# A change to a kernel

A Trainium2 kernel in raw Bass. Each change is traced through the code before it is run; then its result is given, and at the end why.

## The inputs

From the reference program:

~~~python
D_MODEL = 1024
BATCH = 1
SEQ = 512
DEPTH = 1
SSM_WIDTH = 512
SSM_GROUP = 16
SSM_GROUPS = SSM_WIDTH // SSM_GROUP
SSM_STATE = 64
DT_MIN = 1e-3
DT_MAX = 1e-1
N_HEADS = 8
HEAD_DIM = 64
ATTN_WIDTH = N_HEADS * HEAD_DIM
IDX_HEADS = 8
IDX_DIM = 64
TOPK_MAX = 256
Q_BLOCK = 128
N_EXPERTS = 64
TOP_K = 8
N_GROUPS = 8
TOPK_GROUPS = 4
EXPERT_DIM = 256
SHARED_DIM = 256
ROUTED_SCALE = 2.5
DISPATCH_BLOCK = 128
EPS = 1e-6
IN_SPLIT_SIZES = (SSM_WIDTH, ATTN_WIDTH, HEAD_DIM, HEAD_DIM, IDX_HEADS * IDX_DIM, IDX_DIM, IDX_HEADS, D_MODEL, D_MODEL)
IN_WIDTH = SSM_WIDTH + ATTN_WIDTH + 2 * HEAD_DIM + IDX_HEADS * IDX_DIM + IDX_DIM + IDX_HEADS + 2 * D_MODEL
kernel_name = "hybrid_s5_dsa_moe_adaln_block"
~~~

The reference program's inputs, by name, type and shape:

~~~text
x: float32 [1, 512, 1024]
c: float32 [1, 1024]
w_ada: float32 [1, 1024, 6144]
b_ada: float32 [1, 6144]
norm1_g: float32 [1, 1024]
w_in: float32 [1, 1024, 3784]
ssm_lambda_re: float32 [1, 32, 64]
ssm_lambda_im: float32 [1, 32, 64]
ssm_log_dt: float32 [1, 32]
ssm_b_re: float32 [1, 32, 64, 16]
ssm_b_im: float32 [1, 32, 64, 16]
ssm_c_re: float32 [1, 32, 16, 64]
ssm_c_im: float32 [1, 32, 16, 64]
ssm_d: float32 [1, 512]
ssm_w_glu: float32 [1, 512, 512]
ssm_b_glu: float32 [1, 512]
w_proj_ssm: float32 [1, 512, 1024]
w_proj_attn: float32 [1, 512, 1024]
w_out: float32 [1, 1024, 1024]
norm2_g: float32 [1, 1024]
w_router: float32 [1, 1024, 64]
router_bias: float32 [1, 64]
w_exp_gate: float32 [1, 64, 1024, 256]
w_exp_up: float32 [1, 64, 1024, 256]
w_exp_down: float32 [1, 64, 256, 1024]
w_sh_gate: float32 [1, 1024, 256]
w_sh_up: float32 [1, 1024, 256]
w_sh_down: float32 [1, 256, 1024]
norm_f_g: float32 [1024]
~~~

## The kernel

This version passes the check below. Parts that the changes do not touch are left out, as marked.

~~~python
import math
from contextlib import ExitStack
import concourse.bass as bass
from concourse import mybir
F32 = mybir.dt.float32
I32 = mybir.dt.int32
BF16 = mybir.dt.bfloat16
ALU = mybir.AluOpType
ACT = mybir.ActivationFunctionType
AX = mybir.AxisListType
P = 128
SEQ, DM = 512, 1024
TT, KD = SEQ // P, DM // P
# ... lines 14 to 24 left out
MASKED, TAKEN, LIM = -1.0e30, -3.0e38, -2.0e38
# ... lines 26 to 45 left out
def passes_in_order():
# ... lines 47 to 49 left out
    for kind in ORDER_OF_PASSES:
# ... lines 51 to 58 left out
        elif kind == "H":
# ... lines 60 to 77 left out
    column = {r: c for c, r in enumerate(ranks)}
# ... lines 79 to 84 left out
LOAD_OF = {j: n for n, j in enumerate(LOADS)}
FIRST_PASS, LAST_PASS = {}, {}
for _p, _units in enumerate(PASSES):
# ... lines 88 to 101 left out
BLOCK = {g: n for n, g in enumerate((i, s) for i in range(TT) for s in range(i + 1))}
def groups_in_order():
# ... lines 104 to 129 left out
    o += [(n, d) for d in range(4) for n in ("pa", "ps")]
    o += [("ga", d) for d in range(4, 8)]
    o += [(n, d) for d in range(4, 8) for n in ("pa", "ps")]
# ... lines 133 to 137 left out
BY_VECTOR = {"idx", "cT", "K", "mod", "ada", "v1", "v2", "lg", "xT", "lt", "ps", "pa", "out", "cn", "ids", "gP", "pos", "cnt"}
ORDER = {g: n for n, g in enumerate(groups_in_order())}
# ... lines 140 to 144 left out
def stream_items():
    o = [("A", n) for n in range(4)] + [("ssm", 0), ("misc", 0), ("qi", 0), ("gs", 0), ("q", 0), ("ga", 0), ("glu", 0), ("gs", 1)]
    o += [("pp", 0), ("pp", 1), ("ga", 1), ("out", 0), ("out", 1), ("sh", 0), ("shd", 0)]
    return o
ITEMS = {g: n for n, g in enumerate(stream_items())}
# ... lines 150 to 155 left out
LAST_USE.update({(_n, _h): (_n if _n != "pp" else "ps", 4 * _h + 3) for _n in ("gs", "ga", "pp") for _h in range(2)})
DMAS = {"misc": 3, "pp": 2, "sh": 2, ("A", 3): 2}
def a3(ap, n):
    return ap.rearrange("p (a b) -> p a b", a=n)
def build(nc, a, out):
    U2D = nc.dram_tensor("u2_rows", (SEQ, DM), F32, kind="Internal").ap()
    YD = nc.dram_tensor("expert_rows", (SEQ * EK, DM), F32, kind="Internal").ap()
    OVD = nc.dram_tensor("more_blocks", (MAXOV + 1, 4), I32, kind="Internal").ap()
    UD = nc.dram_tensor("u_ssm_rows", (SEQ, SW), F32, kind="Internal").ap()
    MODD = nc.dram_tensor("modulation_rows", (2, 2 * DM), F32, kind="Internal").ap()
    ctx = ExitStack()
    with ctx:
        def sb(name, shape, dt=F32):
            return ctx.enter_context(nc.sbuf_tensor(name, shape, dt))
# ... lines 170 to 172 left out
        H = sb("H", [P, TT, DM])
        ADA = sb("ADA", [P, 7 * DM])
        GATE2 = ADA[:, 6 * DM:7 * DM]
        uTs = sb("uTs", [P, KD * SEQ])
        uT = a3(uTs[:, :], KD)
        XT = sb("XT", [P, TT * DM])
# ... lines 179 to 181 left out
        UB = sb("UB", [P, 4096])
        ut4 = a3(UB[:, :], TT)
# ... lines 184 to 186 left out
        apart = [ADA[:, 0:2048], XT[:, 2048:4096]]
        scT64 = ADA[0:NE, 1024:1536]
        u2t4 = a3(XT[:, :], TT)
        kT = sb("kT", [P, SEQ])
        kiT = sb("kiT", [P, SEQ])
        vw = sb("vw", [P, TT, 72])
        GB = sb("GB", [P, DM])
        ident = sb("ident", [P, P])
        ones = sb("ones", [P, P])
        lower = sb("lower", [P, P])
        iota = sb("iota", [P, SEQ + HALF])
        sm = sb("sm", [P, 432])
        csil, c_in = sm[:, 0:8], sm[:, 8:16]
        ssq, rstd = sm[:, 16:20], sm[:, 20:24]
# ... lines 201 to 206 stand in the diff
        minus = sm[0:4, 428:432]
        tokp, tokt = sm[:, 192:196], sm[:, 276:280]
        pp1 = sm[:, 197:198]
        top8 = sm[:, 200:208]
        dsk = sm[0:GH, 208:240]
        rank_of = sm[0:NE, 300:300 + NE]
        junk1, junkp = sm[:, 240:241], sm[:, 242:243]
        kd = sm[0:GH, 300:428]
        score = sb("score", [P, 1152])
        sc_of = {1: score[:, 0:256], 2: score[:, 256:640], 3: score[:, 640:1152]}
        K16s = ADA[:, 5 * DM:6 * DM]
        K16 = K16s[64:64 + GH, :]
        uperm = K16s[0:NC, :]
        lamn = K16s[0:G, 0:256]
# ... lines 221 to 227 left out
        BAb, W2b = [BA, GATE2], [W2, ADA[:, 3 * DM:4 * DM]]
# ... lines 229 to 233 left out
        Hw = H[:].rearrange("p t d -> p (t d)")
# ... lines 235 to 244 left out
        max_rows = [GB[:, 512 * n:512 * (n + 1)] for n in range(2)]
        yaT = a3(work[:, 4352:6400], 4)
        sab = a3(work[:, 6400:8448], 4)
        tmpv = work[:, 8448:8960]
        sgb2 = a3(work[:, 8960:11008], 4)
        part_of_w = [Hw[:, 0:2048], Hw[:, 2048:4096], work[:, 0:2048], work[:, 2048:4096]]
        mod_sum = XT[:, 2048:4096]
        tmp2 = ADA[:, 0:512]
        wshd = [[GB[:, 0:512], kiT[:, :]], [GB[:, 512:1024], score[:, 0:512]]]
        sgb = a3(ADA[:, 0:2048], 4)
        ps = [ctx.enter_context(nc.psum_tensor(f"ps{b}", [P, 512], F32)) for b in range(8)]
        S = {}
        for n in """x_in c_in norm_in lam_in ct_in bt_in dt_in dsk_in bglu_in bias_in consts
                c_silu dt_exp angles sines squares u_tile ada_sum ada_row mod_sum x_again ada_out ada_in pool_turn u_perm inverse root empties ov_em b_ok ba_ok ca_ok w2_ok phase_args phases zeros place_ok shd_in shd_done shd_out sums_ok scan_zero g1_in rstd_ok modulation u_ok_v u_ok_s gates_ok toeplitz
                u_rows u_chunks rotated relu_done causal dist max_zero minus_ok mask_ok prob av_done y_att y2_ok mixed h_out
                u2_tile u2_rows masks chosen ranked weighed ids_ok slots
# ... lines 261 to 267 stand in the diff
        gathered = [ctx.enter_context(nc.semaphore(f"gathered{n}")) for n in range(2)]
        b_in = [ctx.enter_context(nc.semaphore(f"b_in{n}")) for n in range(3)]
        mod_in = [ctx.enter_context(nc.semaphore(f"modulation_in{n}")) for n in range(4)]
        rows_in = [ctx.enter_context(nc.semaphore(f"rows_in{n}")) for n in range(SLOTS + 1)]
        s_in = [ctx.enter_context(nc.semaphore(f"stream_in{s}")) for s in range(APART + 1)]
        gu_in = [ctx.enter_context(nc.semaphore(f"expert_gate_up_in{s}")) for s in range(SLOTS)]
        dn_in = [ctx.enter_context(nc.semaphore(f"expert_down_in{s}")) for s in range(SLOTS)]
        def bank(g):
            return ps[ORDER[g] % NB]
        def done(eng, g):
            eng.wait_ge(S["group_done"], ORDER[g] + 1)
            return bank(g)
        def taken(eng, g):
            v, n = TAKEN_OUT[g]
            eng.wait_ge(S["out_vector" if v else "out_scalar"], n)
# ... lines 283 to 292 left out
        def unused(eng, g):
            if g[0] == "A":
# ... lines 295 to 319 left out
        tok8 = sm[:, 284:288]
        ids = kT[0:1, 256:256 + NE].bitcast(I32)
        part_row = [sm[:, 280 + n:281 + n] for n in range(2)]
        part_place = [sm[:, 288 + n:289 + n] for n in range(2)]
# ... lines 324 to 342 left out
        idf = scr[:, 1312:1376]
        gT = ADA[0:NE, 1024:1536]
        ovrow = kT[0:1, 0:4 * (MAXOV + 2)].bitcast(I32)
        ovi = kT[:, 320:324].bitcast(I32)
        assert (MAXOV + 1) % 8 == 0 and 4 * (MAXOV + 2) <= 256
        OVG = (MAXOV + 1) // 4
        shared = [scr[:, 512:1024], scr[:, 0:512]]
        tmpd = scr[:, 1376:1888]
        SHD = [(t, n) for n in range(2) for t in range(TT)]
        def added(eng, p):
            if p >= 0:
                eng.wait_ge(y_added[p % 2], 16 * (p // 2 + 1))
        token_rows = YD.rearrange("(t p k) d -> t p (k d)", p=P, k=EK)
        PAIR = 2 * DM
# ... lines 357 to 363 stand in the diff
        home_in = [h for n, r in enumerate(slots_by_end)
                   for h in ((gu_in[r], 32 * n_loads[r]), (dn_in[r], 16 * n_loads[r]), (rows_in[n], 0))] + [(rows_in[SLOTS], 0)]
        row_in = {g: home_in[n] for n, g in enumerate(read_order)}
        def rows_arrived(eng, t, q):
            sem, before = row_in[t, q]
            eng.wait_ge(sem, before + 16)
        FURTHER = slots_by_end[SLOTS - 2:]
        block = ctx.enter_context(nc.Block())
        def reduce_angle(E, link, ang, n, t):
            link(E.tensor_scalar(n, ang, 1.0 / TWO_PI, MAGIC, ALU.mult, ALU.add))
            link(E.tensor_scalar(n, n, MAGIC, None, ALU.subtract))
            for c in (C1, C2, C3):
                link(E.tensor_scalar(t, n, c, None, ALU.mult))
                link(E.tensor_tensor(ang, ang, t, ALU.subtract))
# ... lines 378 to 384 left out
        def _(sp):
            def load(g):
# ... lines 387 to 397 left out
                if k == "A":
# ... lines 399 to 409 left out
                elif k == "pp":
                    for j, w in enumerate(("w_proj_ssm", "w_proj_attn")):
# ... lines 412 to 415 left out
                elif k == "sh":
                    for j, w in enumerate(("w_sh_gate", "w_sh_up")):
# ... lines 418 to 420 left out
            def rows_of_part(part):
# ... lines 422 to 425 left out
                for half in range(2):
                    c0 = DM * (2 * part + half)
                    to = GATE2 if c0 == 5 * DM else ADA[:, c0:c0 + DM]
                    sp.dma_start(to, MODD[part - 1:part, DM * half:DM * (half + 1)].broadcast_to((P, DM))).then_inc(S["ada_in"], 16)
            def state_tables():
                for dst, pair in ((B1, ("ssm_b_re", "ssm_b_im")), (B2, ("ssm_b_im", "ssm_b_re"))):
                    for half, w in enumerate(pair):
                        sp.dma_start(a3(dst, G)[64 * half:64 * half + 64], a[w][0].rearrange("g p h -> p g h")).then_inc(S["bt_in"], 16)
                for j in range(4):
                    for n, pair in enumerate((("ssm_c_re", "ssm_c_im"), ("ssm_c_im", "ssm_c_re"))):
                        for half, w in enumerate(pair):
# ... lines 437 to 442 left out
            sp.dma_start(H[:], a["x"][0].rearrange("(t p) d -> p t d", p=P)).then_inc(S["x_in"], 16)
# ... lines 444 to 448 left out
            for n in range(4):
                load(("A", n))
# ... lines 451 to 532 left out
            with sp.Fori(0, 4) as ja:
                with sp.If(n_ov > ja * OVG):
                    with sp.Fori(0, OVG // 2) as jb:
                        jj = ja * (OVG // 2) + jb
                        for u in range(2):
                            j = jj * 2 + u
                            with sp.If(n_ov > j + 2):
                                sp.wait_ge(S["ov_y"], j + 3)
                                sp.wait_ge(S["ov_x"], j * 16 + 48)
                                further(j + 2, u)
            sp.wait_ge(S["ov_sum"], n_ov + 1)
            for n, (t, q) in enumerate(read_order):
# ... lines 545 to 549 left out
                if n == 3 * SLOTS:
                    sp.wait_ge(S["all_added"], 1)
                    sp.wait_ge(S["ov_xs"], 1)
                    sp.wait_ge(S["ov_xv"], 1)
                sp.dma_start(y_part[t, q], token_rows[t][:, PAIR * q:PAIR * (q + 1)]).then_inc(row_in[t, q][0], 16)
            for t in range(TT - 1):
                sp.wait_ge(S["final"], t + 1)
                sp.dma_start(out[0, P * t:P * (t + 1), :], H[:, t, :]).then_inc(S["out_done"], 16)
            for n in range(2):
                sp.wait_ge(S["last_half"], n + 1)
                c = slice(512 * n, 512 * (n + 1))
                sp.dma_start(out[0, P * (TT - 1):P * TT, c], H[:, TT - 1, c]).then_inc(S["out_done"], 16)
            sp.wait_ge(S["out_done"], 16 * (TT + 1))
        @block.gpsimd
        def _(pool):
            n_o = [0]
            E = nc.gpsimd
            def link(ins):
                n_o[0] += 1
                ins.then_inc(S["pool_o"], 1)
                pool.wait_ge(S["pool_o"], n_o[0])
# ... lines 571 to 578 left out
            link(E.memset(ident[:], 0.0))
            E.affine_select(out=lower[:], in_=ones[:], compare_op=ALU.is_gt, fill=0.0, base=0,
                            pattern=[[1, P]], channel_multiplier=-1)
            E.affine_select(out=ident[:], in_=ident[:], compare_op=ALU.not_equal, fill=1.0, base=0,
# ... lines 583 to 643 left out
            def s5_tables(q):
# ... lines 645 to 656 left out
                for lo, n in ((0, 4), (4, 4), (8, 1)):
                    tt(v4(T512[:, 0:QG * n * GH]), coef(Z, n, q), powers(AimS, lo, n, q))
                    last = E.tensor_tensor(v4(CA)[:, :, lo:lo + n], v4(CA)[:, :, lo:lo + n],
                                           v4(T512[:, 0:QG * n * GH]), ALU.subtract)
                    if lo < 8:
                        link(last)
                last.then_inc(S["ca_ok"], 1)
                pool.wait_ge(S["ca_ok"], q + 1)
                tt(v4(W2), coef(Z, 8, q), powers(Are, 1, 8, q))
                for lo in (0, 4):
                    tt(v4(T512), coef(X, 4, q), powers(AimS, lo + 1, 4, q))
                    last = E.tensor_tensor(v4(W2)[:, :, lo:lo + 4], v4(W2)[:, :, lo:lo + 4], v4(T512), ALU.add)
                    if lo == 0:
                        link(last)
                last.then_inc(S["w2_ok"], 1)
# ... lines 672 to 680 left out
            E.memset(GB[:], 0.0).then_inc(S["max_zero"], 1)
            for i in range(TT):
                last = E.iota(Mb[i], [[1, P * (i + 1)]], base=-P * i, channel_multiplier=-1,
                              allow_small_or_imprecise_dtypes=True)
                if i == 0:
                    link(last)
                    last = E.affine_select(out=Mb[0], in_=Mb[0], compare_op=ALU.is_ge, fill=MASKED, base=0,
                                           pattern=[[-1, P]], channel_multiplier=1)
                last.then_inc(S["dist"], 1)
# ... lines 690 to 694 left out
            for n, home in enumerate(MOD_HOME):
# ... lines 696 to 704 left out
                if n == 11:
                    pool.wait_ge(S["mod_sum"], 10)
                    pool.dma_start(H[:], a["x"][0].rearrange("(t p) d -> p t d", p=P)).then_inc(S["x_again"], 16)
# ... lines 708 to 743 left out
            for _ in range(2):
                pool.sem_inc(S["ov_y"], 1)
                pool.sem_inc(S["ov_yo"], 1)
# ... lines 747 to 749 left out
            for p in range(NP):
# ... lines 751 to 754 left out
                if p == NP - 2:
# ... lines 756 to 758 left out
                    pool.sem_inc(S["ov_sum"], 1)
# ... lines 760 to 771 left out
            for _ in range(2):
                pool.sem_inc(S["ov_go"], 1)
            with pool.Fori(0, 4) as ja:
                with pool.If(n_ov > ja * OVG):
                    with pool.Fori(0, OVG // 2) as jb:
                        jj = ja * (OVG // 2) + jb
                        for u in range(2):
                            j = jj * 2 + u
                            with pool.If(n_ov > j):
                                pool.wait_ge(S["ov_idx"], j + 2)
                                gather(1 - u, OC + 1 - u, S["ov_x"])
                                pool.wait_ge(S["ov_yo"], j * 2 + 4)
                                scatter(ye[u], AC + u, S["ov_add"])
                                pool.wait_ge(S["ov_add"], j * 16 + 16)
                                pool.sem_inc(S["ov_go"], 1)
# ... lines 787 to 793 stand in the diff
            for t in range(TT - 1):
                pool.wait_ge(S["fin_scaled"], t + 1)
                E.tensor_tensor(H[:, t], H[:, t], GB[:], ALU.mult).then_inc(S["final"], 1)
        @block.scalar
        def _(act):
            A = nc.scalar.activation
            n_o = [0]
            def link(ins):
                n_o[0] += 1
                ins.then_inc(S["scalar_o"], 1)
                act.wait_ge(S["scalar_o"], n_o[0])
            for j, w in enumerate(("ssm_lambda_re", "ssm_lambda_im")):
                for half in range(2):
                    act.dma_start(lamn[:, P * j + 64 * half:P * j + 64 * half + 64], a[w][0]).then_inc(S["lam_in"], 16)
            act.dma_start(dtb, a["ssm_log_dt"][0:1, :].broadcast_to((P, G))).then_inc(S["dt_in"], 16)
# ... lines 809 to 811 left out
            A(csil, c_in, ACT.Silu).then_inc(S["c_silu"], 1)
            act.wait_ge(S["dt_in"], 16)
            A(dtb, dtb, ACT.Exp).then_inc(S["dt_exp"], 1)
            takes(A(lam, done(act, ("lam", 0))[:, 0:64], ACT.Copy), ("lam", 0))
            act.wait_ge(S["x_in"], 16)
            for t in range(TT):
                link(A(UB[:, DM:2 * DM], H[:, t, :], ACT.Square, accum_out=ssq[:, t:t + 1]))
            A(junk1, ssq[:, 3:4], ACT.Copy).then_inc(S["squares"], 1)
            def root(c, count):
                act.wait_ge(S["inverse"], count)
                A(rstd[:, c], rstd[:, c], ACT.Sqrt).then_inc(S["root"], 1)
            def out_copy(g, dst, width=512, func=ACT.Copy, view=None):
                b = done(act, g)
                src = b[:, 0:width] if view is None else view(b)
                takes(A(dst, src, func), g)
            root(slice(0, TT), 1)
            act.wait_ge(S["rstd_ok"], 1)
            for t in range(TT):
                A(ut4[:, t], H[:, t], ACT.Copy, scale=rstd[:, t:t + 1]).then_inc(S["u_tile"], 1)
# ... lines 831 to 834 left out
            A(E9, E9, ACT.Exp)
            A(AimS, AimS, ACT.Sin)
            A(Are, Are, ACT.Sin).then_inc(S["sines"], 1)
# ... lines 838 to 840 left out
            def phases(q):
                act.wait_ge(S["phase_args"], q + 1)
                A(SINb[q], SINb[q], ACT.Sin)
                A(COSb[q], COSb[q], ACT.Sin).then_inc(S["phases"], 1)
            def arrange_u(q):
# ... lines 846 to 849 left out
                A(uperm.rearrange("c (g s h) -> c s g h", g=QG, s=CH), src.rearrange("c s (g h) -> c s g h", g=QG),
                  ACT.Copy).then_inc(S["u_perm"], 1)
# ... lines 852 to 855 left out
            def s5_apply(q):
# ... lines 857 to 870 left out
                for g in range(QG):
                    o = NC * (g % 2)
                    ins = A(Yv[:, QG * q + g], b[o:o + NC, P * (g // 2):P * (g // 2 + 1)].rearrange("c (t h) -> c t h", h=GH), ACT.Copy)
                takes(ins, ("y", q))
            def indexer(i):
                w = P * (i + 1)
                for h in range(NH):
# ... lines 878 to 880 left out
                    A(b[:, 0:w], b[:, 0:w], ACT.Relu).then_inc(S["relu_done"], 1)
            act.wait_ge(S["modulation"], 1)
            taken(act, ("uT", TT - 1, 1))
            for k in range(1, KD, 2):
                A(uT[:, k], uT[:, k], ACT.Identity, scale=scT[:, k:k + 1], bias=shT[:, k:k + 1]).then_inc(S["u_ok_s"], 1)
# ... lines 886 to 890 left out
            for half in range(2):
                A(kiT[64 * half:64 * half + 64], b[0:64, :], ACT.Copy)
                ins = A(kT[64 * half:64 * half + 64], b[64:128, :], ACT.Copy)
            takes(ins, ("kkT", 0))
            b = done(act, ("vwT", 0))
            takes(A(vwT, b[0:72, :], ACT.Copy), ("vwT", 0))
# ... lines 897 to 913 left out
            for m in range(4):
                b = done(act, ("qT", m))
                for par in range(2):
                    o, h = 64 * par, 2 * m + par
                    ins = A(qT[o:o + 64, m, :], b[o:o + 64, :], ACT.Copy, scale=2.0 ** (h + 1) * HD ** -0.5)
# ... lines 919 to 921 left out
            A(sgb, sgb, ACT.Sigmoid)
            for step in steps_of_attention():
# ... lines 924 to 929 left out
                elif kind == "L":
                    n = BLOCK[i, step[2]]
                    for par in range(2):
                        taken(act, ("lt", i, step[2], par))
                        e = eb[(2 * n + par) % 6]
                        for m in range(4):
                            ins = A(e[:, P * m:P * (m + 1)], e[:, P * m:P * (m + 1)], ACT.Exp, scale=2.0 ** -(2 * m + par + 1))
# ... lines 937 to 940 left out
            A(sab, sab, ACT.Sigmoid)
            A(sgb2, sgb2, ACT.Sigmoid).then_inc(S["gates_ok"], 1)
            for m in range(4):
                b = done(act, ("glu", m))
                takes(A(eb[m], b[:], ACT.Sigmoid, bias=bglu[:, m:m + 1]), ("glu", m))
# ... lines 946 to 948 left out
            act.dma_start(GB[:], a["norm2_g"][0:1, :].broadcast_to((P, DM))).then_inc(S["norm_in"], 16)
# ... lines 950 to 952 left out
            for t in range(TT):
# ... lines 954 to 957 left out
                A(ADA[:, DM:2 * DM], H[:, t, :], ACT.Square, accum_out=ssq[:, t:t + 1]).then_inc(S["squares"], 1)
                root(slice(t, t + 1), 2 + t)
            turned(TT - 1)
            b = done(act, ("rt", 0))
            takes(A(scT64, b[0:NE, :], ACT.Sigmoid), ("rt", 0))
# ... lines 963 to 968 left out
            def copy_x(par, tr, count, s):
                act.wait_ge(tr, count)
                A(xgT[par][:, 0:4], a3(ps[1][:, :], 4), ACT.Copy).then_inc(s, 1)
            def silu(gu, count, s):
                act.wait_ge(gu, count)
                A(hg, ps[0][:, 0:ED], ACT.Silu).then_inc(s, 1)
            taken(act, ("sh", 3))
            copy_x(0, S["x_tr"], 1, S["x_out_s"])
            for p in range(NP):
                if p == len(SHD) + 1:
                    act.wait_ge(S["shd_out"], len(SHD))
                    act.dma_start(GB[:], a["norm_f_g"].rearrange("(a d) -> a d", a=1).broadcast_to((P, DM))).then_inc(S["norm_in"], 16)
                silu(S["gu_done"], p + 1, S["g_silu"])
                if p + 1 < NP:
                    copy_x((p + 1) % 2, S["x_tr"], p + 2, S["x_out_s"])
                else:
                    copy_x(0, S["ov_xt"], 1, S["ov_xs"])
            act.wait_ge(S["ov_row"], 16)
            n_ov = act.value_load(ovrow[0:1, 0:1], min_val=0, max_val=MAXOV)
            with act.Fori(0, 4) as ja:
                with act.If(n_ov > ja * OVG):
                    with act.Fori(0, OVG // 2) as jb:
                        jj = ja * (OVG // 2) + jb
                        for u in range(2):
                            j = jj * 2 + u
                            with act.If(n_ov > j):
# ... lines 995 to 1007 stand in the diff
            n_o = [0]
            def link(ins):
                n_o[0] += 1
                ins.then_inc(S["vector_o"], 1)
                dve.wait_ge(S["vector_o"], n_o[0])
            def signal(ins, s, count):
                ins.then_inc(S[s], 1)
                dve.wait_ge(S[s], count)
            def out(ins, g):
                takes(ins, g)
                taken(dve, g)
            def ada_row(part):
                dve.wait_ge(b_in[part], 64)
                dve.wait_ge(S["ada_sum"], 4 + part)
                V.tensor_tensor(ada_rows[part], ada_rows[part], ps[5][:, :], ALU.add).then_inc(S["ada_row"], 1)
            def rms_scale(c, count):
                link(V.tensor_scalar(var[:, c], ssq[:, c], 1.0 / DM, EPS, ALU.mult, ALU.add))
                V.reciprocal(rstd[:, c], var[:, c]).then_inc(S["inverse"], 1)
                dve.wait_ge(S["root"], count)
                link(V.tensor_tensor(newt[:, c], rstd[:, c], rstd[:, c], ALU.mult))
                link(V.tensor_tensor(newt[:, c], newt[:, c], var[:, c], ALU.mult))
                link(V.tensor_scalar(newt[:, c], newt[:, c], -0.5, 1.5, ALU.mult, ALU.add))
                link(V.tensor_tensor(rstd[:, c], rstd[:, c], newt[:, c], ALU.mult))
            dve.wait_ge(S["squares"], 1)
            rms_scale(slice(0, TT), 1)
            V.tensor_copy(junk1, rstd[:, 0:1]).then_inc(S["rstd_ok"], 1)
# ... lines 1034 to 1039 left out
            V.tensor_copy(junk1, scT[:, 0:1]).then_inc(S["modulation"], 1)
# ... lines 1041 to 1043 left out
            def s5_kernel(q):
# ... lines 1045 to 1047 left out
                link(V.tensor_tensor(a3(kd, QG), bc(ident[0:GH, 0:GH], QG, 1), bc(dsk[:, QG * q:QG * (q + 1)], GH, 2), ALU.mult))
# ... lines 1049 to 1089 left out
            def top_k(i, r0, r1):
                if r0 == 0:
                    dve.wait_ge(S["causal"], i)
                for _ in range(r0, r1):
                    link(V.max(top8, sc_of[i]))
                    link(V.match_replace(sc_of[i], top8, sc_of[i], TAKEN))
# ... lines 1096 to 1114 left out
            top_k(1, 0, 16)
            top_k(2, 0, 16)
# ... lines 1117 to 1140 left out
                if n >= 3:
                    dve.wait_ge(S["av_done"], n - 2)
                for par in range(2):
                    g = ("lt", i, s, par)
                    ins = V.tensor_tensor(a3(eb[(2 * n + par) % 6], 4), a3(done(dve, g)[:, :], 4), bc(MTb[i][:, P * s:P * (s + 1)], 4, 1), ALU.add)
                    takes(ins, g)
            def attended(i):
                dve.wait_ge(S["av_done"], BLOCK[i, i] + 1)
                link(V.reciprocal(tmpv, ps[7][:, :]))
                V.tensor_tensor(yaT[:, :, P * i:P * (i + 1)], a3(ps[6][:, :], 4), a3(tmpv, 4), ALU.mult).then_inc(S["y_att"], 1)
            V.tensor_scalar(minus, ident[0:4, 0:4], -1.0, None, ALU.mult).then_inc(S["minus_ok"], 1)
            dve.wait_ge(S["minus_ok"], 1)
            dve.wait_ge(S["max_zero"], 1)
            mask(0)
# ... lines 1155 to 1170 stand in the diff
            top_k(3, 9, 12)
            masked(2, 0)
            masked(2, 1)
            top_k(3, 12, 16)
            mask(3)
            masked(2, 2)
            largest(3, 0, 2)
            attended(2)
            largest(3, 2, 4)
            spread(3)
            for s in range(4):
                masked(3, s)
            attended(3)
            for m in range(4):
# ... lines 1185 to 1199 left out
            summed = 0
            dve.wait_ge(S["gates_ok"], 1)
            for d in range(KD):
# ... lines 1203 to 1205 left out
                b = done(dve, ("ps", d))
                out(V.tensor_tensor(tmpv, b[:], (sgb, sgb2)[d // 4][:, d % 4], ALU.mult), ("ps", d))
                signal(V.tensor_tensor(mixT[:, d], mixT[:, d], tmpv, ALU.add), "mixed", d + 1)
                modulation_terms(summed, summed + MOD_STEPS.get(d, 0))
                summed += MOD_STEPS.get(d, 0)
# ... lines 1211 to 1214 left out
            for t in range(TT):
                for n in range(2):
                    b = done(dve, ("out", t, n))
                    hh = H[:, t, 512 * n:512 * (n + 1)]
                    out(V.tensor_tensor(tmp2, b[:], ADA[:, 2 * DM + 512 * n:2 * DM + 512 * (n + 1)], ALU.mult), ("out", t, n))
                    signal(V.tensor_tensor(hh, hh, tmp2, ALU.add), "h_out", 2 * t + n + 1)
                if t == 0:
                    dve.wait_ge(S["ada_in"], 16 * 4)
                    link(V.scalar_tensor_tensor(ADA[:, 4 * DM:5 * DM], ADA[:, 4 * DM:5 * DM], 1.0, GB[:], ALU.add, ALU.mult))
                dve.wait_ge(S["squares"], 2 + t)
                rms_scale(slice(t, t + 1), 2 + t)
                link(V.scalar_tensor_tensor(u2t4[:, t], H[:, t], rstd[:, t:t + 1], ADA[:, 4 * DM:5 * DM], ALU.mult, ALU.mult))
                signal(V.tensor_tensor(u2t4[:, t], u2t4[:, t], ADA[:, 3 * DM:4 * DM], ALU.add), "u2_tile", t + 1)
# ... lines 1228 to 1307 left out
            def take_list(col, to, s, count, L=ps[5]):
# ... lines 1309 to 1317 left out
            def copy_x(par, tr, count, s):
                dve.wait_ge(tr, count)
                V.tensor_copy(xgT[par][:, 4:8], a3(ps[2][:, :], 4)).then_inc(s, 1)
            def hidden(si, count, s):
                dve.wait_ge(si, count)
                V.tensor_tensor(hs, hg, ps[0][:, ED:2 * ED], ALU.mult).then_inc(s, 1)
            def hidden_t(ht, count, s):
                dve.wait_ge(ht, count)
                V.tensor_copy(hTe, a3(ps[3][:, 0:2 * P], 2)).then_inc(s, 1)
# ... lines 1327 to 1329 left out
            for p in range(2):
                dve.wait_ge(S["list_done"], p + 1)
                take_list(p, p, em_s, p + 1, ps[6])
# ... lines 1333 to 1349 left out
            def shared_out(n_th):
                t, n = SHD[n_th]
                hh = H[:, t, 512 * n:512 * (n + 1)]
                dve.wait_ge(S["shd_done"], n_th + 1)
                signal(V.tensor_tensor(tmpd, ps[4][:, :], GATE2[:, 512 * n:512 * (n + 1)], ALU.mult), "shd_out", n_th + 1)
# ... lines 1355 to 1360 left out
            def gated(par, col):
                for n in range(2):
                    c = slice(512 * n, 512 * (n + 1))
                    ins = V.scalar_tensor_tensor(ye[par][:, c], ps[6 + n][:, :], gat[:, col:col + 1], GATE2[:, c], ALU.mult, ALU.mult)
# ... lines 1365 to 1400 left out
            with dve.Fori(0, 4) as ja:
                with dve.If(n_ov > ja * OVG):
                    with dve.Fori(0, OVG // 2) as jb:
                        jj = ja * (OVG // 2) + jb
                        for u in range(2):
                            j = jj * 2 + u
                            with dve.If(n_ov > j):
                                more_hot(j + 1, 1 - u)
                                dve.wait_ge(S["ov_ldone"], j + 2)
                                dve.wait_ge(S["ov_yo"], j * 2 + 2)
                                take_list(OC + 1 - u, None, (S["ov_em"], S["ov_idx"]), j + 2)
                                hidden(S["ov_silu"], j + 1, S["ov_h"])
                                copy_x(1 - u, S["ov_xt"], j + 2, S["ov_xv"])
                                hidden_t(S["ov_ht"], j + 1, S["ov_hts"])
                                dve.wait_ge(S["ov_y"], j + 3)
                                dve.wait_ge(S["ov_go"], j + 1)
                                added(dve, NP - 2)
                                added(dve, NP - 1)
# ... lines 1419 to 1452 stand in the diff
            mm = nc.tensor.matmul
            def tr(o, i):
                k = i.shape[0]
                return nc.tensor.transpose(o, i, ident[0:k, 0:k])
            def begin(g):
                n = ORDER[g]
                assert n == begun[0], (g, n, begun[0])
                begun[0] += 1
                if n >= NB:
                    taken(pe, AT[n - NB])
                return bank(g)
            def end(ins):
                ins.then_inc(S["group_done"], 1)
            begun = [0]
# ... lines 1467 to 1471 left out
            def product(g, chunks, rows_=P, cols=512):
                b = begin(g)
                for k, (l, r) in enumerate(chunks):
                    ins = mm(b[0:rows_, 0:cols], l, r, start=(k == 0), stop=(k == len(chunks) - 1))
# ... lines 1476 to 1481 left out
            def ada_piece(n):
                j = n
                slot = arrived(pe, ("A", n))
# ... lines 1485 to 1487 left out
                for k in range(2):
                    col = csil[:, 2 * j + k:2 * j + k + 1].broadcast_to((P, 32))
                    for q in range(4):
                        ins = mm(ps[5][32 * q:32 * (q + 1), :], col, w[k][:, 512 * q:512 * (q + 1)],
                                 start=(j == 0 and k == 0), stop=(j == 3 and k == 1))
                ins.then_inc(S["ada_sum"], 1)
            def modulation_part(part):
                pe.wait_ge(S["ada_row"], part)
                pe.wait_ge(S["mod_sum"], KD * part)
                for q in range(4):
                    ins = mm(ps[5][32 * q:32 * (q + 1), :], ones[:, 0:32], mod_sum[:, 512 * q:512 * (q + 1)], start=True, stop=True)
# ... lines 1499 to 1508 left out
            def s5_build(q):
# ... lines 1510 to 1516 left out
                for n in range(2):
                    b = begin(("K", q, n))
                    for g in range(4):
                        gg = 4 * n + g
                        CA = CAb[q % 2]
                        ins = mm(b[0:GH, P * g:P * (g + 1)], Xb[:, GH * (QG * q + gg):GH * (QG * q + gg + 1)],
# ... lines 1523 to 1530 left out
            def s5_apply(q):
# ... lines 1532 to 1534 left out
                for g in range(QG):
                    ins = mm(b[:, NC * g:NC * (g + 1)], W1[:, P * g:P * (g + 1)], uc[:, NC * g:NC * (g + 1)], start=True, stop=True)
                end(ins)
                b = begin(("v2", q))
                for g in range(QG):
                    for half in range(2):
                        o = 64 * half
                        ins = mm(b[o:o + 64, NC * g:NC * (g + 1)], W1[:, P * g + 64 - o:P * g + P - o], uc[:, NC * g:NC * (g + 1)],
# ... lines 1543 to 1552 left out
                for j in range(QG // 2):
                    both = [(gg, slice(NC * gg, NC * (gg + 1)), b[NC * (gg % 2):NC * (gg % 2 + 1), P * j:P * (j + 1)])
                            for gg in (2 * j, 2 * j + 1)]
                    for gg, c, o in both:
                        mm(o, GC[:, c], CA[:, 144 * gg + GH:144 * (gg + 1)], start=True, stop=False)
                    for gg, c, o in both:
                        mm(o, GS[:, c], W2[:, P * gg:P * (gg + 1)], start=False, stop=False)
                    for gg, c, o in both:
                        ins = mm(o, uc[:, c], W3[:, P * gg:P * (gg + 1)], start=False, stop=True)
# ... lines 1562 to 1571 left out
            for t in range(TT):
                pe.wait_ge(S["u_tile"], t + 1)
                transposed_rows("uT", t, ut4)
# ... lines 1575 to 1582 left out
            for t in range(TT):
                b = begin(("ssm", t))
                for k in range(KD):
                    if t == 0:
                        pe.wait_ge(S["u_ok_s" if k % 2 else "u_ok_v"], k // 2 + 1)
                    ins = mm(b[:, :], uT[:, k, P * t:P * (t + 1)], w[:, k], start=(k == 0), stop=(k == KD - 1))
# ... lines 1589 to 1596 left out
            end(product(("vwT", 0), [(w[:, k, P:P + 72], uT[:, k]) for k in range(KD)], rows_=72))
# ... lines 1598 to 1631 left out
            def by_query(i, j0, j1):
                w, nb = P * (i + 1), heads_per_bank(i)
                for j in range(j0, j1):
                    b = [begin(("lg", i, j, par)) for par in range(2)]
                    for k in range(nb):
                        ins = [mm(b[par][:, w * k:w * (k + 1)], qT[64 * par:64 * par + 64, j * nb + k, P * i:P * (i + 1)],
# ... lines 1638 to 1655 left out
            def by_key(i, s):
                b = [begin(("lt", i, s, par)) for par in range(2)]
                for par in range(2):
                    o = 64 * par
                    mm(a3(b[par][:, :], 4), kT[o:o + 64, P * s:P * (s + 1)], qT[o:o + 64, :, P * i:P * (i + 1)], start=True, stop=False)
                taken(pe, ("xT", i))
                for par in range(2):
                    o = 64 * par
                    end(mm(b[par][:, :], ones[o:o + 64, :], max_rows[i % 2][o:o + 64, :], start=False, stop=True))
            def values(i, s):
# ... lines 1666 to 1669 left out
                for to, left in ((6, vw[:, s, 0:HD]), (7, ones[:, 0:HD])):
                    for par in range(2):
                        ins = mm(ps[to][64 * par:64 * par + 64, :], left, eb[(2 * n + par) % 6], start=(s == 0), stop=(s == i))
# ... lines 1673 to 1692 left out
            def branches(half):
                wp = arrived(pe, ("pp", half))
                for d in range(4 * half, 4 * half + 4):
                    for name, y, o in (("pa", yaT, 2048), ("ps", y2T, 0)):
                        if name == "ps" and d == 0:
# ... lines 1698 to 1706 left out
            def rows_out(b, t, n, k0, k1):
                for k in range(k0, k1):
                    ins = mm(b[:, :], mixT[:, k, P * t:P * (t + 1)], w[n][:, k], start=(k == 0), stop=(k == KD - 1))
# ... lines 1710 to 1727 left out
            def scores(b, c0, c1):
                for k in range(KD):
                    ins = mm(b[0:NE, c0:c1], wr[:, k], uT[:, k, c0:c1], start=(k == 0), stop=(k == KD - 1))
# ... lines 1731 to 1737 left out
            def shared_part(b, m, k0, k1):
                for k in range(k0, k1):
                    ins = mm(b[:, :], w[:, k, P * m:P * (m + 1)], uT[:, k], start=(k == 0), stop=(k == KD - 1))
# ... lines 1741 to 1751 left out
            for t in range(TT):
                mm(b[:, 0:NE], ones[:], Mm[:, t], start=(t == 0), stop=(t == TT - 1))
            for t in range(TT):
                ins = mm(b[0:NE, NE:NE + 1], Mm[:, t], ones[:, 0:1], start=(t == 0), stop=(t == TT - 1))
# ... lines 1756 to 1767 left out
            for t in range(TT):
                ins = mm(b[:, NE * t:NE * (t + 1)], gT[:, P * t:P * (t + 1)], perm, start=True, stop=True)
# ... lines 1770 to 1773 left out
            for t in range(TT):
                for q in range(t + 1):
                    ins = mm(b[:, NE * t:NE * (t + 1)], (ones if q < t else lower)[:], Mm[:, q], start=(q == 0), stop=(q == t))
# ... lines 1777 to 1779 left out
            def make_list(hot_p, rhs, s, L=ps[5]):
                for t in range(TT):
                    ins = mm(L[:, 0:RC], hot_p[:, t], rhs(t), start=(t == 0), stop=(t == TT - 1))
                ins.then_inc(s, 1)
            def turn_x(par, s):
                for k in range(KD):
                    ins = tr(ps[1 + k // 4][:, P * (k % 4):P * (k % 4 + 1)], xg[par].rearrange("s (p k) -> s k p", k=KD)[:, k])
                ins.then_inc(s, 1)
            def gate_up(par, r, s):
                for k in range(KD):
                    ins = mm(a3(ps[0][:, :], 2), xgT[par][:, k], wgu[r][:, k], start=(k == 0), stop=(k == KD - 1))
                ins.then_inc(s, 1)
            def tiles(units):
                t = []
                for j, _, r0, n in units:
                    w = QUARTER if len(units) == 2 and units[0][3] == SLIM else n
                    for lo in range(r0, r0 + n, w):
                        t.append((slice(lo, lo + w), j, LOAD_OF[j] % SLOTS))
                return t
            def list_pass(p, L=ps[5]):
# ... lines 1800 to 1803 left out
                for t in range(TT):
                    for c, j, _ in tiles(units):
                        ins = mm(L[c, 0:RC], hot_p[:, t, c], RG[:, t, j, :], start=(t == 0), stop=(t == TT - 1))
                ins.then_inc(S["list_done"], 1)
            def gate_up_pass(p):
# ... lines 1809 to 1816 left out
                for k in range(KD):
                    for c, _, r in tiles(units):
                        ins = mm(a3(ps[0][c, :], 2), xgT[par][:, k, c], wgu[r][:, k], start=(k == 0), stop=(k == KD - 1))
                ins.then_inc(S["gu_done"], 1)
            def turn_h(s):
                for k in range(2):
                    ins = tr(ps[3][:, P * k:P * (k + 1)], hs.rearrange("s (p k) -> s k p", k=2)[:, k])
                ins.then_inc(s, 1)
            def down(r, s):
                for n in range(2):
                    for k in range(2):
                        ins = mm(ps[6 + n][:, :], hTe[:, k], a3(wdn[r], 2)[:, k, 512 * n:512 * (n + 1)], start=(k == 0), stop=(k == 1))
                ins.then_inc(s, 1)
            def down_pass(p):
# ... lines 1831 to 1841 left out
                for n in range(2):
                    for k in range(2):
                        for c, _, r in tiles(units):
                            ins = mm(ps[6 + n][c, :], hTe[:, k, c], a3(wdn[r], 2)[:, k, 512 * n:512 * (n + 1)], start=(k == 0), stop=(k == 1))
# ... lines 1846 to 1851 left out
            for p in range(2):
# ... lines 1853 to 1856 left out
                list_pass(p, ps[6])
# ... lines 1858 to 1860 left out
            def shared_down(n_th):
# ... lines 1862 to 1866 left out
                for k in range(2):
                    ins = mm(ps[4][:, :], shared[k][:, P * t:P * (t + 1)], wshd[k][n], start=(k == 0), stop=(k == 1))
# ... lines 1869 to 1902 left out
            with pe.Fori(0, 4) as ja:
                with pe.If(n_ov > ja * OVG):
                    with pe.Fori(0, OVG // 2) as jb:
                        jj = ja * (OVG // 2) + jb
                        for u in range(2):
                            j = jj * 2 + u
                            with pe.If(n_ov > j):
                                more_list(j + 1, 1 - u)
                                pe.wait_ge(S["ov_xs"], j + 1)
                                pe.wait_ge(S["ov_xv"], j + 1)
                                pe.wait_ge(ov_w[u], jj * 48 + 48)
                                gate_up(u, FURTHER[u], S["ov_gu"])
                                pe.wait_ge(S["ov_x"], j * 16 + 32)
                                turn_x(1 - u, S["ov_xt"])
                                pe.wait_ge(S["ov_h"], j + 1)
                                turn_h(S["ov_ht"])
                                pe.wait_ge(S["ov_hts"], j + 1)
                                pe.wait_ge(S["ov_xs"], j + 2)
                                pe.wait_ge(S["ov_xv"], j + 2)
                                pe.wait_ge(S["ov_yo"], j * 2 + 2)
                                down(FURTHER[u], S["ov_y"])
# ... lines 1924 to 1948 stand in the diff
          "w_sh_down", "norm_f_g"]
def kernel(**inputs):
    import numpy as np
    import concourse.bacc as bacc
    from concourse.bass_utils import run_bass_kernel_spmd
    nc = bacc.Bacc("TRN2", target_bir_lowering=False, num_devices=1)
    arrays, aps = {}, {}
    for name in INPUTS:
        v = np.ascontiguousarray(inputs[name])
        arrays[f"in_{name}"] = v
        aps[name] = nc.dram_tensor(f"in_{name}", v.shape, mybir.dt.from_np(v.dtype), kind="ExternalInput").ap()
    out = nc.dram_tensor("out_dram", (1, SEQ, DM), F32, kind="ExternalOutput").ap()
    build(nc, aps, out)
    r = run_bass_kernel_spmd(nc, [arrays], core_ids=[0])
    return r.results[0]["out_dram"]
~~~

## The check

Each version is built for the chip and then run in the instruction-level simulator with its race detector on. The run must end, and the outputs must be finite and agree with the reference within bounds. A version can fail by a data race, a semaphore race, a deadlock, NaN or inf, wrong values, a read of memory that it has not written, or a refusal by the build. The simulator fills memory that was never written with NaN and refuses most reads of bytes that still belong to an earlier tile.

## Change 1, to the kernel above

~~~diff
--- before.py
+++ after.py
@@ -201,6 +201,7 @@
         sg, nsg = sm[:, 24:25], sm[:, 25:26]
         bglu = sm[:, 28:32]
         shT, scT, g1T = sm[:, 252:260], sm[:, 260:268], sm[:, 268:276]
+        sq_half = [ssq, sm[:, 292:296]]
         var, newt = sm[:, 244:248], sm[:, 248:252]
         wis = sm[:, 32:64].rearrange("p (t h) -> p t h", t=TT)
         mx = sm[:, 64:96]
@@ -261,7 +262,7 @@
                 group_done out_scalar out_vector vector_o scalar_o pool_o
                 x_zero slot_hot list_done list_out x_tr x_out_s x_out_v gu_done g_silu h_ok hT_done hT_out expert_done
                 y_out_v ov_list ov_out ov_row ov_go ov_hot ov_ldone ov_idx ov_x ov_xt ov_xs ov_xv ov_gu
-                ov_silu ov_h ov_ht ov_hts ov_y ov_yo ov_add ov_sum all_added folded fin_rms fin_scaled fin_add fin_sq last_half final out_done""".split():
+                ov_silu ov_h ov_ht ov_hts ov_y ov_yo ov_add ov_sum all_added folded folded_v rows_added fin_rms fin_scaled fin_sq last_half final out_done""".split():
             S[n] = ctx.enter_context(nc.semaphore(n))
         y_added = [ctx.enter_context(nc.semaphore(f"y_added{n}")) for n in range(2)]
         ov_w = [ctx.enter_context(nc.semaphore(f"ov_weights{n}")) for n in range(2)]
@@ -357,7 +358,8 @@
         last_load = {n % SLOTS: n for n in range(NE)}
         slots_by_end = sorted(range(SLOTS), key=lambda r: LAST_PASS[last_load[r]])
         read_order = [(t, q) for q in range(4) for t in range(TT)]
-        FOLDED = [(2, 1), (3, 1), (2, 2), (3, 2)]
+        FOLDED = [(0, 1), (1, 1), (2, 1), (3, 1), (2, 2), (3, 2)]
+        FOLDED_V = [(0, 2), (1, 2)] + [(t, 3) for t in range(TT)]
         part_homes = [slots[r][:, PAIR * n:PAIR * (n + 1)] for r in slots_by_end for n in range(3)] + [XT[:, 0:PAIR]]
         y_part = {g: part_homes[n] for n, g in enumerate(read_order)}
         n_loads = [sum(n % SLOTS == r for n in range(NE)) for r in range(SLOTS)]
@@ -787,7 +789,7 @@
                                 pool.sem_inc(S["ov_sum"], 1)
             pool.wait_ge(S["ov_x"], n_ov * 16 + 16)
             pool.sem_inc(S["all_added"], 1)
-            for n, (t, q) in enumerate(FOLDED):
+            for t, q in FOLDED:
                 rows_arrived(pool, t, q)
                 y = y_part[t, q]
                 E.tensor_tensor(y[:, 0:DM], y[:, 0:DM], y[:, DM:2 * DM], ALU.add).then_inc(S["folded"], 1)
@@ -995,13 +997,19 @@
                                 silu(S["ov_gu"], j + 1, S["ov_silu"])
                                 copy_x(1 - u, S["ov_xt"], j + 2, S["ov_xs"])
             A(junk1, tokp[:, 0:1], ACT.Sqrt)
+            def scaled(t):
+                act.wait_ge(S["fin_rms"], t + 1)
+                for n in range(2):
+                    ins = A(H[:, t, 512 * n:512 * (n + 1)], ps[2 * t + n][:, :], ACT.Copy, scale=rstd[:, t:t + 1])
+                ins.then_inc(S["fin_scaled"], 1)
             for t in range(TT):
-                act.wait_ge(S["fin_add"], t + 1)
-                A(ut4[:, t], H[:, t, :], ACT.Square, accum_out=ssq[:, t:t + 1]).then_inc(S["fin_sq"], 1)
+                for n in range(2):
+                    act.wait_ge(S["sums_ok"], 2 * t + n + 1)
+                    link(A(ut4[:, t, 512 * n:512 * (n + 1)], ps[2 * t + n][:, :], ACT.Square, accum_out=sq_half[n][:, t:t + 1]))
+                A(junk1, ssq[:, t:t + 1], ACT.Copy).then_inc(S["fin_sq"], 1)
                 root(slice(t, t + 1), 6 + t)
-                if t < TT - 1:
-                    act.wait_ge(S["fin_rms"], t + 1)
-                    A(H[:, t, :], H[:, t, :], ACT.Copy, scale=rstd[:, t:t + 1]).then_inc(S["fin_scaled"], 1)
+                if t:
+                    scaled(t - 1)
         @block.vector
         def _(dve):
             V = nc.vector
@@ -1155,16 +1163,16 @@
             mask(1)
             largest(0, 0, 1)
             largest(1, 0, 2)
-            top_k(3, 0, 6)
+            top_k(3, 0, 4)
             spread(0)
             spread(1)
             mask(2)
             masked(0, 0)
             masked(1, 0)
             masked(1, 1)
+            top_k(3, 4, 9)
             largest(2, 0, 2)
             attended(0)
-            top_k(3, 6, 9)
             largest(2, 2, 4)
             attended(1)
             spread(2)
@@ -1419,34 +1427,32 @@
                                 row_of_sum(AC + u, OC + u)
                                 gated(u, OC + u).then_inc(S["ov_yo"], 2)
             dve.wait_ge(S["norm_in"], 32)
-            def add_rows(t, q, ks):
+            for t in range(TT):
+                rows_arrived(dve, t, 0)
+                link(V.tensor_tensor(H[:, t], H[:, t], y_part[t, 0][:, 0:DM], ALU.add))
+                V.tensor_tensor(H[:, t], H[:, t], y_part[t, 0][:, DM:2 * DM], ALU.add).then_inc(S["rows_added"], 1)
+            def fold(t, q):
                 rows_arrived(dve, t, q)
-                for k in ks:
-                    link(V.tensor_tensor(H[:, t], H[:, t], y_part[t, q][:, DM * k:DM * (k + 1)], ALU.add))
+                y = y_part[t, q]
+                V.tensor_tensor(y[:, 0:DM], y[:, 0:DM], y[:, DM:2 * DM], ALU.add).then_inc(S["folded_v"], 1)
             def scaled(t):
                 c = slice(t, t + 1)
                 dve.wait_ge(S["fin_sq"], t + 1)
+                link(V.tensor_tensor(ssq[:, c], ssq[:, c], sq_half[1][:, c], ALU.add))
                 rms_scale(c, 6 + t)
                 if t < TT - 1:
                     V.tensor_copy(junk1, rstd[:, c]).then_inc(S["fin_rms"], 1)
                     return
-                for d in (slice(0, DM // 2), slice(DM // 2, DM)):
-                    V.scalar_tensor_tensor(H[:, t, d], H[:, t, d], rstd[:, c], GB[:, d], ALU.mult, ALU.mult).then_inc(S["last_half"], 1)
-            def sums_added(t):
                 for n in range(2):
-                    c = slice(512 * n, 512 * (n + 1))
-                    dve.wait_ge(S["sums_ok"], 2 * t + n + 1)
-                    ins = V.tensor_tensor(H[:, t, c], H[:, t, c], ps[2 * t + n][:, :], ALU.add)
-                ins.then_inc(S["fin_add"], 1)
-            for t in range(TT):
-                add_rows(t, 0, (0, 1))
-            for t in range(2):
-                add_rows(t, 2, (1,))
-            for t in range(TT):
-                add_rows(t, 3, (1,))
-                sums_added(t)
-                if t:
-                    scaled(t - 1)
+                    d = slice(512 * n, 512 * (n + 1))
+                    V.scalar_tensor_tensor(H[:, t, d], ps[2 * t + n][:, :], rstd[:, c], GB[:, d], ALU.mult, ALU.mult).then_inc(S["last_half"], 1)
+            for t, q in FOLDED_V[:4]:
+                fold(t, q)
+            scaled(0)
+            fold(*FOLDED_V[4])
+            scaled(1)
+            fold(*FOLDED_V[5])
+            scaled(2)
             scaled(TT - 1)
         @block.tensor
         def _(pe):
@@ -1924,25 +1930,26 @@
             pe.wait_ge(S["ov_xs"], 1)
             pe.wait_ge(S["ov_xv"], 1)
             pe.wait_ge(S["y_out_v"], NP)
-            summed = set()
-            def rows_summed(t, q, ks):
+            started = set()
+            def summed(t, rows_, last=False):
+                for n in range(2):
+                    ins = mm(ps[2 * t + n][:, :], ident[:], rows_[:, 512 * n:512 * (n + 1)], start=t not in started, stop=last)
+                    if last:
+                        ins.then_inc(S["sums_ok"], 1)
+                started.add(t)
+            def folded(t, q):
                 if (t, q) in FOLDED:
                     pe.wait_ge(S["folded"], FOLDED.index((t, q)) + 1)
                 else:
-                    rows_arrived(pe, t, q)
-                for n in range(2):
-                    for k in ks:
-                        ins = mm(ps[2 * t + n][:, :], ident[:], y_part[t, q][:, DM * k + 512 * n:DM * k + 512 * (n + 1)],
-                                 start=(t not in summed and k == ks[0]), stop=(q == 3))
-                    if q == 3:
-                        ins.then_inc(S["sums_ok"], 1)
-                summed.add(t)
-            for t in range(2):
-                rows_summed(t, 1, (0, 1))
-            for t, q in FOLDED[:2] + [(0, 2), (1, 2)] + FOLDED[2:]:
-                rows_summed(t, q, (0,))
+                    pe.wait_ge(S["folded_v"], FOLDED_V.index((t, q)) + 1)
+                summed(t, y_part[t, q][:, 0:DM], q == 3)
             for t in range(TT):
-                rows_summed(t, 3, (0,))
+                pe.wait_ge(S["rows_added"], t + 1)
+                summed(t, H[:, t])
+                folded(t, 1)
+            for q in (2, 3):
+                for t in range(TT):
+                    folded(t, q)
 INPUTS = ["x", "c", "w_ada", "b_ada", "norm1_g", "w_in", "ssm_lambda_re", "ssm_lambda_im", "ssm_log_dt", "ssm_b_re",
           "ssm_b_im", "ssm_c_re", "ssm_c_im", "ssm_d", "ssm_w_glu", "ssm_b_glu", "w_proj_ssm", "w_proj_attn", "w_out",
           "norm2_g", "w_router", "router_bias", "w_exp_gate", "w_exp_up", "w_exp_down", "w_sh_gate", "w_sh_up",
~~~

### Trace

1. The diff, hunk by hunk.
- Names: `sq_half = [ssq, sm[:, 292:296]]` adds four columns of `sm`.
- Semaphores: `folded_v` and `rows_added` come in; `fin_add` goes.
- `FOLDED` grows to six parts; `FOLDED_V` names six parts for the vector engine.
- Pool: the loop over `FOLDED` loses an unused index and has six trips.
- Scalar: squares are read from banks `2t` and `2t+1`. A copy to `junk1` carries `fin_sq`. `scaled(t)` writes `H[:, t]` from PSUM for t = 0..2.
- Vector, attention part: `top_k(3, …)` is cut at 4 and 9 instead of 6 and 9.
- Vector, tail: q = 0 parts are added to `H`, six parts are folded in place, the two square sums are added, and the last tile is written from banks 6 and 7.
- Tensor: `H` and the folded parts q = 1, 2, 3 pass through `ident` into the eight banks.

2. Do columns 292:296 meet another name? Printed neighbours are `tok8` 284:288, `part_place` 288 and 289, `rank_of` and `kd` from 300. No printed name covers 292 to 295. Some definitions are left out, so only the printed ones can be cleared. The columns are written by the scalar `accum_out` before the vector reads them.

3. Do the `top_k` trips still add up? The ranges are 0-4, 4-9, 9-12, 12-16, sixteen trips in order, on `sc_of[3]`. `r0 == 0` occurs once, so `causal` is waited once. `mask(2)` already ran after a piece of `top_k(3, …)` had overwritten `top8`, so `top8` carries nothing to it. The moved piece has no wait on another engine and cannot close a cycle. Closed.

4. Is every part summed once? `H` gets both halves of q = 0, with a `link` between the two adds. Pool folds (0,1), (1,1), (2,1), (3,1), (2,2), (3,2). Vector folds (0,2), (1,2), (0,3), (1,3), (2,3), (3,3). That is all twelve parts for q = 1..3, without overlap. Each fold adds `y[:, DM:2*DM]` into `y[:, 0:DM]`, and `summed` reads only `y_part[t, q][:, 0:DM]`. The sum is complete.

5. Do the accumulation flags hold? For t = 0, `start=t not in started` is True for both n, and `started.add(t)` follows the n loop. Each bank therefore gets exactly one start, from the `H` matmul, and each bank has one group. Later matmuls have start False; q = 3 is last and increments `sums_ok` for each bank. The order is t = 0..3 with n = 0, 1, so bank `2t+n` is covered by count `2t+n+1`. This closes for the values.

6. Are the banks free at the first matmul? The waits on `ov_xs`, `ov_xv` and `y_out_v` stay. Now `rows_added` is waited as well. It comes from a vector instruction that follows that engine's reads of banks 5, 6 and 7 on a strict FIFO. For the scalar reads in the overflow loop, PE waits on `ov_xs` at `j + 2` and on `ov_h` before `down`. Nothing new is exposed.

7. Counts and deadlock. Vector performs `rows_added` 1..4, then folds 0..3, giving `folded_v` = 4. PE needs `rows_added` 1..4 and `folded` 1..4 in its first loop. It needs `folded_v` 1, 2 and `folded` 5, 6 for q = 2, then `folded_v` 3 for (0,3). `sums_ok` reaches 2, scalar raises `fin_sq` to 1, and vector `scaled(0)` raises `inverse` to 6 (one early count plus four earlier). Scalar then raises `root` to 6, and vector raises `fin_rms` to 1.
Middle trip: `folded_v` 4 was already given, so `sums_ok` 3 and 4 come without vector's help. `fin_sq` 2 meets vector's `scaled(1)` after fold index 4, and scalar `scaled(0)` needs only `fin_rms` 1.
Last trip: `folded_v` 6 is given before vector's `scaled(2)`, so `sums_ok` reaches 8. Scalar waits on `inverse` 9, and vector gives it in `scaled(3)` after `fin_sq` 4. Scalar's `scaled(2)` waits on `fin_rms` 3, given earlier. `fin_scaled` reaches 3, as pool needs, and `last_half` reaches 2. No cycle.

8. `H` and the banks at the end. Scalar `scaled(0)` overwrites `H[:, 0]`, which PE read as a moving operand. The chain is `sums_ok` 2, `fin_sq` 1, `fin_rms` 1; the `H` matmuls precede that `sums_ok` on PE, and the Trainium skill's tensor page says matmuls complete in program order. The write is ordered. Vector reads banks 6 and 7 after `fin_sq` 4, when scalar's squares of them are complete, while scalar may read banks 4 and 5. These are different banks, so there is no collision.

9. `ssq` and `rstd`. Both squares for t end in `link`, then `A(junk1, ssq[:, t:t + 1], ACT.Copy).then_inc(S["fin_sq"], 1)` runs. Vector's add to `ssq[:, c]` waits for that, so the read by the copy is over. Scalar's `scaled(t-1)` reads a finished `rstd` column behind `fin_rms`. Closed for these columns.

10. What of the destination `junk1`, column 240 of `sm`? Two engines now write it repeatedly: scalar in the line above, and vector in `V.tensor_copy(junk1, rstd[:, c]).then_inc(S["fin_rms"], 1)`. For t = 0, scalar's write precedes vector's through `fin_sq` 1. The next pair is vector's copy for t = 0 and scalar's copy for t = 1.
After its `root` for t = 0, scalar goes straight to t = 1, since `if t:` skips `scaled`. Its waits before the t = 1 copy are `sums_ok` 3 and 4 and its own `scalar_o`. Those sums depend on `folded_v` 4, which vector raised before `scaled(0)`, and on pool and PE, neither of which waits for `fin_rms` here. Scalar's wait on `fin_rms` 1 stands in `scaled(0)`, after the t = 1 copy and after `root`.
Vector meanwhile waits for `root` 6, does four linked small operations, and writes `junk1`. Its next wait on scalar is `fin_sq` 2, after that write. So neither order is enforced: two engines write the same four bytes on all partitions with nothing between them.

11. Did the earlier version have this pair? There the square itself carried `fin_sq`. The tail's only scalar write of `junk1` was `A(junk1, tokp[:, 0:1], ACT.Sqrt)`, which preceded `fin_sq` 1 and therefore every vector write. The added copy creates the hazard. It repeats for t = 2 against vector's t = 1 copy, and likewise for t = 3 against t = 2. The value is never read, so results would not show it, but the accesses are an unordered write against a write.

12. Weighing. Sums, flags, counts and bank use close. The unordered writes of `junk1` by scalar (t = 1) and vector (t = 0) are present on every schedule in the ordering sense, whichever lands first. A race detector that follows semaphores should stop there, before any output is compared. The forecast is a data race on `sm` column 240; the remaining doubt is whether the detector reports two dead writes.

Verdict before the run: it fails with a data race (chance of passing: 10 in 100).

### Result

The version failed with a data race.

~~~text
RaceCondition: Single-core race (core 0)
WRITE(sm) without proper synchronization with prior op WRITE(sm) which is DVE instruction #1055, but this WRITE is only synchronized with DVE instructions through #1050.
Prior Instruction I-6258 : DVE TensorCopy wait:S[vector_o]>=294 out=[dt.float32@sm_set+240:[[432, 128], [1, 1]]] in=[dt.float32@sm_set+20:[[432, 128], [1, 1]]]  update:S[fin_rms]++1
Current Instruction I-3942 : ACT Activation wait:S[scalar_o]>=8 out=[dt.float32@sm_set+240:[[432, 128], [1, 1]]] in=[dt.float32@sm_set+17:[[432, 128], [1, 1]], 0, 1, 0] func=ActivationFunctionType.Copy  update:S[fin_sq]++1
  Fil
~~~

## Trying a fix

Step 10 found this: DVE #1055 is vector's t = 0 copy (`sm` 20 to 240, `fin_rms`); scalar's t = 1 copy (17 to 240, `fin_sq`) knows DVE only through #1050. The added copy is unnecessary: the second square can carry `fin_sq`, leaving no scalar write there to order.

~~~diff
--- before.py
+++ after.py
@@ -1006,6 +1006,8 @@
                 for n in range(2):
                     act.wait_ge(S["sums_ok"], 2 * t + n + 1)
-                    link(A(ut4[:, t, 512 * n:512 * (n + 1)], ps[2 * t + n][:, :], ACT.Square, accum_out=sq_half[n][:, t:t + 1]))
-                A(junk1, ssq[:, t:t + 1], ACT.Copy).then_inc(S["fin_sq"], 1)
+                    ins = A(ut4[:, t, 512 * n:512 * (n + 1)], ps[2 * t + n][:, :], ACT.Square, accum_out=sq_half[n][:, t:t + 1])
+                    if n == 0:
+                        link(ins)
+                ins.then_inc(S["fin_sq"], 1)
                 root(slice(t, t + 1), 6 + t)
                 if t:
~~~

No scalar write of `junk1` remains after the table-warming `Sqrt`, which precedes `fin_sq` 1 and so every vector copy in the tail. The first square is still linked before the second starts, so `fin_sq` covers both accumulator columns, and its count stays one per tile. The remaining risk is a fault that this race hid, such as a left-out use of columns 292 to 295 or of the folded slots; the printed counts and orders close. Chance of passing: 86 in 100.

The patched version passed the check.

The patched version passes, though not run on a chip. The patch cures the fault: scalar's per-tile write of `junk1` is gone, and the square carries `fin_sq`, as the squares for the second norm carry `squares`. It gives up only the added copy and the `link` after the second square. The sums, folds and split squares stay. By the same reasoning a destination that no other engine touches would also have served for that copy; this was not run.

## Why change 1 failed

The deciding rule comes from the message: two writes to the same bytes on different engines need a synchronization between them, whether or not the value is read. Before the change, scalar's one tail write of `junk1` ended ahead of the first `fin_sq`, so the waits for the squares also ordered the scratch writes.

No printed line reads `junk1`, so a chip's output would likely be unharmed and only the checker objects; not run on a chip.

The trace in hindsight. The forecast was right, by the real cause. Step 10 decided it, and step 11 correctly found the added copy to be the origin. The recount agrees: `inverse` 6 at t = 0, `folded_v` 4 before `scaled(0)`, twelve folded parts, `fin_rms` 3 in all. The result settles step 12's doubt: the detector does report two dead writes. The later pairs of step 11 (t = 2 and t = 3) are removed by the same repair. Step 2 rested partly on left-out definitions; the patched version keeps columns 292:296 and passes.

To carry over. When an instruction with a throwaway destination is added to carry a semaphore, check whether another engine writes that same scratch column, and trace an order, by a wait or a chain of waits, between each neighbouring pair of writes by different engines across loop trips, even if the value is never read.
